# A change to a kernel

A Trainium2 kernel in raw Bass. Each change is traced through the code before it is run; then its result is given, and at the end why.

## The inputs

From the reference program:

~~~python
D_MODEL = 1024
BATCH = 1
SEQ = 256
DEPTH = 1
CHUNK = 64
D_MIX = D_MODEL
D_SSM = D_MIX // 2
SSM_GROUP = 16
N_SSM_GROUPS = D_SSM // SSM_GROUP
SSM_STATE = 64
D_ATT = D_MIX - D_SSM
HEAD_DIM = 64
N_HEADS = D_ATT // HEAD_DIM
Q_BLOCK = 128
N_EXPERTS = 64
TOP_K = 8
N_EXPERT_GROUPS = 8
TOPK_GROUPS = 4
D_EXPERT = 256
D_SHARED = 256
ROUTED_SCALE = 2.5
TOKEN_BLOCK = 128
EPS = 1e-6
DT_MIN = 1e-3
DT_MAX = 1e-1
LAMBDA_RE_MAX = -1e-4
kernel_name = "hymba_s5_stickbreak_moe_block"
_drawn_inputs = setup_inputs
def setup_inputs(seed: int = 0) -> dict:
    key = jax.random.key(seed)
    ks = jax.random.split(key, 32)
    f32 = jnp.float32
    L, G, P, H = DEPTH, N_SSM_GROUPS, SSM_STATE, SSM_GROUP
    nrm = lambda k, shape, s: jax.random.normal(k, shape, f32) * s
    gain = lambda k, shape: 1.0 + 0.01 * jax.random.normal(k, shape, f32)
    d_in = D_SSM + 3 * D_ATT
    return {
        "x": jax.random.normal(ks[0], (BATCH, SEQ, D_MODEL), f32),
        "g_mix": gain(ks[1], (L, D_MODEL)),
        "w_in": nrm(ks[2], (L, D_MODEL, d_in), D_MODEL ** -0.5),
        "lam_re": -0.5 + 0.01 * jax.random.normal(ks[3], (L, G, P), f32),
        "lam_im": jnp.pi * jnp.arange(P, dtype=f32)[None, None, :]
                  + 0.01 * jax.random.normal(ks[4], (L, G, P), f32),
        "b_re": nrm(ks[5], (L, G, P, H), (2.0 * H) ** -0.5),
        "b_im": nrm(ks[6], (L, G, P, H), (2.0 * H) ** -0.5),
        "c_re": nrm(ks[7], (L, G, H, P), (2.0 * P) ** -0.5),
        "c_im": nrm(ks[8], (L, G, H, P), (2.0 * P) ** -0.5),
        "d_skip": jax.random.normal(ks[9], (L, D_SSM), f32),
        "log_step": jax.random.uniform(ks[10], (L, G), f32, math.log(DT_MIN), math.log(DT_MAX)),
        "w_glu": nrm(ks[11], (L, D_SSM, D_SSM), D_SSM ** -0.5),
        "b_glu": nrm(ks[12], (L, D_SSM), 0.01),
        "g_q": gain(ks[13], (L, HEAD_DIM)),
        "g_k": gain(ks[14], (L, HEAD_DIM)),
        "g_out_ssm": gain(ks[15], (L, D_SSM)),
        "g_out_att": gain(ks[16], (L, D_ATT)),
        "w_out": nrm(ks[17], (L, D_MIX, D_MODEL), D_MIX ** -0.5),
        "g_ffn": gain(ks[18], (L, D_MODEL)),
        "w_router": nrm(ks[19], (L, D_MODEL, N_EXPERTS), D_MODEL ** -0.5),
        "router_bias": nrm(ks[20], (L, N_EXPERTS), 0.01),
        "e_w1": nrm(ks[21], (L, N_EXPERTS, D_MODEL, D_EXPERT), D_MODEL ** -0.5),
        "e_w3": nrm(ks[22], (L, N_EXPERTS, D_MODEL, D_EXPERT), D_MODEL ** -0.5),
        "e_w2": nrm(ks[23], (L, N_EXPERTS, D_EXPERT, D_MODEL), D_EXPERT ** -0.5),
        "s_w1": nrm(ks[24], (L, D_MODEL, D_SHARED), D_MODEL ** -0.5),
        "s_w3": nrm(ks[25], (L, D_MODEL, D_SHARED), D_MODEL ** -0.5),
        "s_w2": nrm(ks[26], (L, D_SHARED, D_MODEL), D_SHARED ** -0.5),
    }
def setup_inputs(seed=0):
    import zlib
    import numpy as np
    out = dict(_drawn_inputs(seed))
    spreads = {}
    factors = {}
    for name, (base, spread) in spreads.items():
        noise = np.random.default_rng([zlib.crc32(name.encode()), seed]).standard_normal(out[name].shape)
        drawn = base * np.exp(spread * noise) if base else spread * noise
        out[name] = __import__('jax').numpy.asarray(drawn.astype(out[name].dtype))
    for name, factor in factors.items():
        out[name] = (out[name] * factor).astype(out[name].dtype)
    return out
~~~

## The kernel

This version passes the check below. Parts that the changes do not touch are left out, as marked.

~~~python
from contextlib import ExitStack
import numpy as np
import concourse.bass as bass
from concourse import mybir
FP32 = mybir.dt.float32
BF16 = mybir.dt.bfloat16
I32 = mybir.dt.int32
ALU = mybir.AluOpType
ACT = mybir.ActivationFunctionType
AX = mybir.AxisListType
D = 1024
T = 256
DS = 512
KT = D // 128
G, P, H = 32, 64, 16
PR = G // 2
# ... lines 17 to 19 left out
E, TOPK, NG, GE, TOPG = 64, 8, 8, 8, 4
F = 256
# ... lines 22 to 27 left out
N_SMALL = 24
# ... lines 29 to 36 left out
N_AHEAD = 4
FIRST_PLAIN = (N_FIXED + PLAIN_AT) // EB + N_AHEAD
N_NORMAL = FIRST_PLAIN + N_PLAIN // EB
N_LAST = N_SMALL // EB - N_AHEAD
# ... lines 41 to 43 left out
         (6, 4, 5, 0), (1, 2, 3, 6), (4, 5), (0, 1, 2, 3), (6, 4, 5, 0),
         (1, 2, 3, 6), (4, 5, 0, 1), (2, 3, 6, 4))
AT2 = ((0, 1, 2, 3), (4, 5, 0, 1), (2, 3, 4, 5), (0, 1, 2, 3), (4, 5),
         (0, 1, 2, 3), (4, 5, 0, 1), (2, 3), (4, 5, 0, 1), (2, 3, 4, 5),
         (0, 1, 2, 3), (4, 5, 0, 1), (2, 3, 4, 5))
HOME13, HOME2 = (5, 0, 1, 2), (0, 1, 2, 3)
END13, END2 = ((3, 6, 4, 5), (0, 1, 2, 3)), ((4, 5, 0, 1), (2, 3, 4, 5))
assert N_LAST == 2 and N_FIRST == len(AT13) == len(AT2) and FIRST_PLAIN <= N_FIRST < N_NORMAL - 1
def times(rooms, s):
# ... lines 53 to 58 stand in the diff
TWO_PI = 2 * np.pi
PI_DOWN = 3.1415925
ROUND_MAGIC = 12582912.0
RSQRT_MAGIC = 1597463007.0
def two_pi_parts():
    parts, rest = [], TWO_PI
    for bits in (10, 10, 24):
        scale = 2.0 ** (bits - 1 - np.floor(np.log2(abs(rest))))
        part = float(np.round(rest * scale) / scale)
        parts.append(float(np.float32(part)))
        rest -= parts[-1]
    return parts
def build(nc, I, out):
    ctx = ExitStack()
    with ctx:
# ... lines 74 to 88 left out
        ps = [ctx.enter_context(nc.psum_tensor(f"bank{i}", [128, 512], FP32)) for i in range(8)]
# ... lines 90 to 114 left out
        bc_in = par(4 * PR * H)
        Braw, Ct = ([bc_in[:, PR * H * (2 * n + i):PR * H * (2 * n + i + 1)].rearrange("p (r h) -> p r h", r=PR)
# ... lines 117 to 157 left out
        PT = reg_d[:, 2048:2304].rearrange("p (a t) -> p a t", a=2)
        silu_o = [ry(F) for _ in range(2)]
        act_o = [ry(F) for _ in range(2)]
        actT = [ry(F).rearrange("p (j s) -> p j s", j=2) for _ in range(2)]
        actT_s = [ry(F).rearrange("p (j s) -> p j s", j=2) for _ in range(2)]
        w_in = wreg[:, :].rearrange("p (n k c) -> p n k c", n=4, k=KT)
        w_out = wreg[:, 0:8192].rearrange("p (k n) -> p k n", k=KT)
        w_glu = wreg[:, 8192:10240].rearrange("p (k n) -> p k n", k=4)
        sh13 = wreg[:, 10240:14336].rearrange("p (k n) -> p k n", k=KT)
        sh2 = wreg[:, 14336:16384].rearrange("p (j n) -> p j n", j=2)
        xTg = wreg[:, 0:2048].rearrange("p (k s) -> p k s", k=KT)
        y_s = reg_d[:, 0:2048].rearrange("p (a d) -> p a d", a=2)
        ringV = ring[:, :].rearrange("p (s w) -> p s w", s=4)
# ... lines 171 to 177 stand in the diff
            return slot2[s], w2_in[s], li * 16 + 16
        def rooms_of(before, loads, table, home, end=None):
            if end is not None:
                again = set(sum(table is AT13 and END13[:end] or table is AT2 and END2[:end] or (), ()))
                return [loads + (times(table, s) + LOADS_BEHIND - N_FIRST + 1) if s in home else times(table, s) + (s in again)
                        for s in (END13 if table is AT13 else END2)[end]], (END13 if table is AT13 else END2)[end]
            it = 0 if before is None else before + 1
            if isinstance(it, int) and it < N_FIRST:
# ... lines 186 to 228 left out
        iota_rank, wide_offs, unranked = sm(RANKED), sm(2 * N_WIDE), sm(1)
        experts = rx(RANKED).bitcast(I32)
        sorting = w_rt.rearrange("p k e -> p (k e)")
        selx = sorting[:, 0:RANKED]
        depth = sorting[:, RANKED:RANKED + MAX_EXTRA]
        offs = sorting[:, 256:256 + RANKED // 2].bitcast(BF16)
        tot = sorting[:, 384:384 + E]
        beats = gt_c.rearrange("p a i j -> p (a i j)")[0:E, 0:E]
# ... lines 237 to 243 stand in the diff
        v_done v_evac gq_ready qkT_done qkT_act
        Et_ready Bbar_ready G_ready E_done E_act K_done K_evac diag_ready T_zero T_dma V_done V_act VT_done S_ready
        z_done zc_ready e_ready ln_ready sp_ready L_ready zi_done w_ready wm_ready pv_done pv_act
        y5_done y5_gelu  yT_done yT_act yT_dve zg_done sig_ready sqs_ready ys_ready sso_done sso_evac
        opa_done oa_added ops_done h_ready h_part ssh_ready rsh_ready hs_ready hT_done hT_act hT_dve p1_ready rest_ready p2_ready parts_ready lg_done scores_ready mask_ready pos_done slots_ready pgT_done pgT_evac selx_ready
        extra_done route_ready P_ready PG_ready slots_copied rx_ready cnt_done first_done dve_chain pool_chain sh_part sh_up sh_silu sh_act sh_T sh_actT acc_added
        gath_done xa xd gt_done gm_act gm_dve up_done silu_done act_ready t_done actT_ready down_done
        y_act y_dve
        comb_mm out_done""".split()
        S = {n: sem(n) for n in names}
        w13_in = [sem(f"w13_in{s}") for s in range(len(room13))]
        w2_in = [sem(f"w2_in{s}") for s in range(len(room2))]
        def chunked(ap):
            return ap.rearrange("p (c q a) -> p a q c", q=4, a=2)
        def y_bank(a):
            return 2 + 2 * a
        out_v = out.rearrange("p (a d) -> p a d", a=2)
        accV = acc.rearrange("p (a d) -> p a d", a=2)
        block = ctx.enter_context(nc.Block())
        @block.sync
        def _(sp):
            sp.dma_start(first_in[:, :], I["first"]).then_inc(S["params_in"], 16)
            sp.dma_start(xT, I["x_turned"].rearrange("p (k t) -> p k t", k=KT)).then_inc(S["xT_in"], 16)
            wi = I["w_in"].rearrange("n p (k c) -> n p k c", k=KT)
            sp.dma_start(w_in[:, 0, 0:KT // 2], wi[0, :, 0:KT // 2]).then_inc(S["wu_lo"], 16)
            sp.dma_start(w_in[:, 0, KT // 2:KT], wi[0, :, KT // 2:KT]).then_inc(S["wu_hi"], 16)
            sp.dma_start(bc_in, I["bc"]).then_inc(S["bc_in"], 16)
            sp.dma_start(acc[:, :], I["x_chunks"]).then_inc(S["x_in"], 16)
            sp.dma_start(x_nat, I["x_rows"]).then_inc(S["nat_in"], 16)
            for n in (1, 2, 3):
                sp.dma_start(w_in[:, n], wi[n]).then_inc(S[("", "wq_in", "wk_in", "wv_in")[n]], 16)
            sp.wait_ge(S["qk_done"], 2)
            sp.dma_start(w_out, I["w_out"].rearrange("o (k p) n -> p (o k) n", k=KT)).then_inc(S["wo_in"], 16)
            sp.wait_ge(S["qk_done"], 4)
            sp.dma_start(w_glu, I["w_glu"].rearrange("o (k p) n -> p (o k) n", k=4)).then_inc(S["glu_in"], 16)
# ... lines 279 to 283 left out
            sp.dma_start(sh13, I["s_w13"].rearrange("p (k n) -> p k n", k=KT)).then_inc(S["sh_in"], 16)
            sp.dma_start(sh2, I["s_w2"].rearrange("o (p j) n -> (o p) j n", j=2)).then_inc(S["sh_in"], 16)
            w13v = I["e_w13"]
            w2v = I["e_w2"]
            def load13(s, e):
                sp.dma_start(room13[s], w13v[bass.ds(e, 1)].rearrange("o p w -> (o p) w")).then_inc(w13_in[s], 16)
            def load2(s, e):
                sp.dma_start(room2[s], w2v[bass.ds(e, 1)].rearrange("o p w -> (o p) w")).then_inc(w2_in[s], 16)
            def load_batch(experts_of, before):
# ... lines 293 to 296 left out
                sp.wait_ge(S["down_done"], before * 2 + 2)
                for e in range(EB):
                    load2(HOME2[e], experts_of[e])
            def load_end(one, two, plain):
# ... lines 301 to 307 left out
                sp.wait_ge(S["down_done"], N_FIRST * 2)
# ... lines 309 to 311 left out
                sp.wait_ge(S["down_done"], plain * 2 + 2)
                load2(0, one[2])
                load2(1, one[3])
                sp.wait_ge(S["up_done"], plain * NPAIR + 2)
                load13(1, two[1])
                load13(2, two[2])
                sp.wait_ge(S["up_done"], end * NPAIR + 2)
                w13 = w13v[bass.ds(two[3], 1)].rearrange("o p w -> (o p) w")
                sp.dma_start(room13[3][:, 0:2048], w13[:, 0:2048]).then_inc(S["last13_in"], 16)
                sp.dma_start(room13[3][:, 2048:4096], w13[:, 2048:4096]).then_inc(w13_in[3], 16)
# ... lines 322 to 332 stand in the diff
                return [expert(at + step * s) for s in range(EB)]
            sp.wait_ge(S["y5_done"], 2)
            sp.wait_ge(S["zi_done"], NH)
            for s in range(EB):
                load13(s, s)
            for s in range(EB):
                load2(s, s)
            load2(4, EB)
            sp.wait_ge(S["zg_done"], 4)
            sp.dma_start(w_rt, I["w_router"].rearrange("o (p k) e -> (o p) k e", k=KT)).then_inc(S["wr_in"], 16)
            sp.dma_start(bias_bc, I["router_bias"].to_broadcast([128, E])).then_inc(S["bias_in"], 16)
            sp.wait_ge(S["opa_done"], 4)
            sp.dma_start(room13[6][:, 2048:4096], w13v[EB, :, 2048:4096]).then_inc(S["pair_in"], 16)
            sp.dma_start(room13[5][:, 1024:2048], w13v[EB + 2, :, 1024:2048]).then_inc(S["fifth_in"], 16)
            sp.wait_ge(S["ops_done"], 4)
            sp.dma_start(room13[6][:, 0:2048], w13v[EB, :, 0:2048]).then_inc(w13_in[6], 16)
            sp.dma_start(room13[5][:, 0:1024], w13v[EB + 2, :, 0:1024]).then_inc(S["fifth_in"], 16)
            sp.wait_ge(S["sh_part"], 1)
            sp.dma_start(room13[4][:, 0:2048], w13v[EB + 1, :, 0:2048]).then_inc(S["pair_in"], 16)
            sp.wait_ge(S["sh_part"], 2)
            sp.dma_start(room13[4][:, 2048:3072], w13v[EB + 1, :, 2048:3072]).then_inc(S["pair_in"], 16)
# ... lines 354 to 358 left out
            sp.wait_ge(S["up_part"], 1)
            sp.dma_start(room13[0][:, 0:2048], w13v[EB + 3, :, 0:2048]).then_inc(S["part_in"], 16)
# ... lines 361 to 371 left out
            sp.wait_ge(S["down_done"], 2)
# ... lines 373 to 384 left out
            sp.wait_ge(S["down_done"], 4)
# ... lines 386 to 391 left out
            sp.wait_ge(S["down_done"], 6)
# ... lines 393 to 399 left out
            sp.wait_ge(S["down_done"], 6)
# ... lines 401 to 410 left out
            sp.wait_ge(S["down_done"], 8)
# ... lines 412 to 424 left out
            sp.wait_ge(S["down_done"], 10)
            load2(4, e0)
            load2(5, e1)
            sp.wait_ge(S["down_done"], 12)
# ... lines 429 to 434 left out
            sp.wait_ge(S["down_done"], 12)
# ... lines 436 to 445 left out
            sp.wait_ge(S["down_done"], 14)
# ... lines 447 to 459 left out
            sp.wait_ge(S["down_done"], 16)
            load2(2, e0)
            load2(3, e1)
            sp.wait_ge(S["down_done"], 18)
# ... lines 464 to 473 left out
            sp.wait_ge(S["down_done"], 18)
            load2(0, e0)
            load2(1, e1)
            sp.wait_ge(S["down_done"], 20)
# ... lines 478 to 487 left out
            sp.wait_ge(S["down_done"], 20)
            load2(4, e0)
            load2(5, e1)
            sp.wait_ge(S["down_done"], 22)
# ... lines 492 to 501 left out
            sp.wait_ge(S["down_done"], 22)
            load2(2, e0)
            load2(3, e1)
            sp.wait_ge(S["down_done"], 24)
# ... lines 506 to 515 left out
            sp.wait_ge(S["down_done"], 24)
            load2(0, e0)
            load2(1, e1)
            sp.wait_ge(S["down_done"], 26)
            load2(2, e2)
            load2(3, e3)
            x_before = sp.value_load(n_before[0:1, :], min_val=N_NORMAL - 2, max_val=N_NORMAL - 2 + MAX_FULL)
            with sp.Fori(N_FIRST, x_before + 1) as before:
                load_batch(listed(before * EB + (EB + PLAIN_AT - FIRST_PLAIN * EB)), before)
# ... lines 525 to 533 stand in the diff
            def step(ins):
                n[0] += 1
                ins.then_inc(S["pool_chain"], 1)
                pool.wait_ge(S["pool_chain"], n[0])
            step(nc.gpsimd.memset(ident[:, :], 0.0))
            nc.gpsimd.affine_select(out=ident[:, :], in_=ident[:, :], compare_op=ALU.not_equal, fill=1.0,
                                    base=0, pattern=[[-1, 128]], channel_multiplier=1).then_inc(S["ident_ready"], 1)
            nc.gpsimd.memset(Tm, 0.0).then_inc(S["T_zero"], 1)
            step(nc.gpsimd.memset(negtri[:, :], -1.0))
# ... lines 543 to 584 left out
        def _(pe):
            def mm(out_, lhsT, rhs, start=True, stop=True, **kw):
                return nc.tensor.matmul(out_, lhsT, rhs, start=start, stop=stop, **kw)
            for a in range(2):
                for k in range(KT):
                    if a == 0:
                        pe.wait_ge(S["xC_odd"] if k % 2 else S["xC_even"], k // 2 + 1)
                        if k % (KT // 2) == 0:
                            pe.wait_ge(S["wu_hi"] if k else S["wu_lo"], 16)
                    last = mm(ps[a][:, :], hnC[:, k, 128 * a:128 * a + 128], w_in[:, 0, k, :], k == 0, k == KT - 1)
                last.then_inc(S["u_done"], 1)
            def project_qk(n, halves):
                pe.wait_ge(S[("", "wq_in", "wk_in")[n]], 16)
# ... lines 598 to 638 left out
            for n in range(4):
                for i in range(2):
                    for m in range(4):
                        for half in range(2):
                            rows = slice(64 * half, 64 * half + 64)
# ... lines 644 to 646 left out
            pe.wait_ge(S["wv_in"], 16)
# ... lines 648 to 650 left out
            for n in (0, 2, 1, 3):
                for m in range(2):
                    for a in range(2):
                        c0 = 512 * (n // 2) + 128 * (2 * (n % 2) + m)
                        last = nc.tensor.transpose(ps[2 + n][:, 256 * m + 128 * a:256 * m + 128 * a + 128],
                                                   qk[:, a, c0:c0 + 128], ident[:, :])
                last.then_inc(S["qkT_done"], 1)
            def scores_of_pair(m):
                if m >= 2:
                    pe.wait_ge(S["w_ready"], 2 * m - 2)
                for a in range(2):
                    for i in range(2):
                        rows, z = slice(64 * i, 64 * i + 64), ps[2 + (2 * m + i) % 4]
# ... lines 664 to 674 left out
            def values_of_pair(m):
# ... lines 676 to 681 left out
                for a in range(2):
                    for i in range(2):
                        h, rows = 2 * m + i, slice(64 * i, 64 * i + 64)
# ... lines 685 to 690 left out
            def s5_output_pair(n):
# ... lines 692 to 695 left out
                for w, st in enumerate((Sr, Si)):
                    for q in range(4):
                        r = 4 * q + n
                        for i in range(2):
                            rows = slice(64 * i, 64 * i + 64)
# ... lines 701 to 734 left out
            pe.wait_ge(S["wo_in"], 16)
            def project_attention(a):
                for hf in range(2):
                    for k in range(4):
                        last = mm(ps[2 + 2 * a + hf][:, :], mixT[:, 4 + k, 128 * a:128 * a + 128],
                                  w_out[:, 4 + k, 512 * hf:512 * hf + 512], k == 0, k == 3)
                        if a == 0 and hf == 0:
# ... lines 742 to 750 left out
            pe.wait_ge(S["glu_in"], 16)
# ... lines 752 to 761 left out
            def project_state(a, hf):
                n = (0, 1, 7, 6)[2 * a + hf]
                if n == 7:
                    pe.wait_ge(S["sso_evac"], 1)
                for k in range(4):
                    last = mm(ps[n][:, :], mixT[:, k, 128 * a:128 * a + 128],
                              w_out[:, k, 512 * hf:512 * hf + 512], k == 0, k == 3)
                    if a == 0 and hf == 0:
                        sums_of_squares(sqs, 0, k)
                last.then_inc(S["ops_done"], 1)
            def turn_h(a):
                pe.wait_ge(S["h_ready"], a + 1)
                av = acc[:, D * a:D * a + D].rearrange("p (m k) -> p k m", k=KT)
# ... lines 775 to 783 left out
            def shared_up(a, ks):
# ... lines 785 to 788 left out
                elif a == 1 and k in (3, 5):
# ... lines 790 to 795 left out
            pe.wait_ge(S["wr_in"], 16)
# ... lines 797 to 799 left out
            pe.wait_ge(S["sh_in"], 32)
# ... lines 801 to 819 left out
            for w, t in enumerate((pos[:, 0, 0:E], pos[:, 1, 0:E], gate[:, 0, 0:E], gate[:, 1, 0:E])):
# ... lines 821 to 870 left out
            def up(it, p, before, kind, loads=None):
                li, slots = rooms_of(before, loads, AT13, HOME13)
                w13, arrived, count = zip(*(weights13(li[2 * p + i], slots[2 * p + i]) for i in range(2)))
                for i in range(2):
                    pe.wait_ge(arrived[i], count[i])
                if isinstance(before, int) and before == 0 and p == 0:
                    pe.wait_ge(S["pair_in"], 48)
                if isinstance(before, int) and before == 0 and p == 1:
                    pe.wait_ge(S["fifth_in"], 32)
                    pe.wait_ge(S["part_in"], 16)
                for k in range(KT):
                    for i in range(2):
                        e = 2 * p + i
                        if kind == "small":
                            rows, bank = slice(32 * e, 32 * e + 32), ps[0]
                        else:
                            rows, bank = slice(64 * i, 64 * i + 64), ps[p]
                        last = mm(bank[rows, :], xTg[:, k, 32 * e:32 * e + 32] if kind == "small" else xTg[:, k, 64 * e:64 * e + 64],
                                  w13[i][:, k, :], k == 0, k == KT - 1)
                    if before is None and p == 0 and k == KT // 2 - 1:
                        last.then_inc(S["up_part"], 1)
                last.then_inc(S["up_done"], 1)
            def up_all(it, before, loads=None, end=None):
                li, slots = rooms_of(before, loads, AT13, HOME13, end)
                w13, arrived, count = zip(*(weights13(li[e], slots[e]) for e in range(EB)))
                for e in range(EB):
                    if end != 1 or slots[e] != 3:
                        pe.wait_ge(arrived[e], count[e])
                    else:
                        pe.wait_ge(S["last13_in"], 16)
                for k in range(KT):
                    if k == KT // 2 and end == 1:
                        pe.wait_ge(arrived[3], count[3])
# ... lines 904 to 913 left out
            def down(it, a, before, kind, loads=None, end=None):
                li, slots = rooms_of(before, loads, AT2, HOME2, end)
                w2, arrived, landed = zip(*(weights2(li[i], slots[i]) for i in range(EB)))
                if a == 0:
                    pe.wait_ge(S["actT_ready"], it * NPAIR + NPAIR)
                    for e in range(EB):
                        pe.wait_ge(arrived[e], landed[e])
                for hf in range(2):
                    for j in range(2):
                        for e in range(EB):
                            if kind == "small":
                                t = actT[0][:, j, 32 * e:32 * e + 32]
                            else:
# ... lines 927 to 933 stand in the diff
                for a in range(2):
                    nc.tensor.transpose(ps[6 + a][:, 0:128], PG[:, a], ident[:, :]).then_inc(S["gt_done"], 1)
            def combine(it, kind, shared=False):
                for a in range(2):
                    pe.wait_ge(S["y_act"], it * 2 + (a + 1))
                    pe.wait_ge(S["y_dve"], it * 2 + (a + 1))
                    for hf in range(2):
                        bank = ps[y_bank(a) + hf]
                        if shared:
                            pe.wait_ge(S["sh_actT"], 2)
                            for j in range(2):
                                mm(bank[:, :], actT_s[a][:, j, :], sh2[:, j, 512 * hf:512 * hf + 512], j == 0, False)
                        mm(bank[:, :], PT[:, a, :], y_s[:, 0 if kind == "small" else a, 512 * hf:512 * hf + 512],
                           not shared, True).then_inc(S["comb_mm"], 1)
            def down_and_combine_last(it, before, loads):
# ... lines 949 to 968 stand in the diff
                pe.wait_ge(S["xa"], it * 2 + 2)
                pe.wait_ge(S["xd"], it * 2 + 2)
                if kind == "small":
                    combine(before, was, shared)
                    turn_slots(it, kind)
                    up_all(it, before, loads, end)
                else:
                    up(it, 0, before, kind, loads)
# ... lines 977 to 998 left out
                if then is None:
                    pe.wait_ge(S["acc_added"], before * 4 + 4)
                    down_and_combine_last(it, before, loads)
                    return
                for a in range(1 if kind == "small" else 2):
                    if before is None and a == 1:
                        pe.wait_ge(S["route_ready"], 1)
                    elif before is not None:
                        pe.wait_ge(S["acc_added"], before * 4 + (2 * a + 2))
# ... lines 1008 to 1013 left out
            x_before = pe.value_load(n_before[0:1, :], min_val=N_NORMAL - 2, max_val=N_NORMAL - 2 + MAX_FULL)
            x_loads = pe.value_load(n_loads[0:1, :], min_val=N_NORMAL - 2 - LOADS_BEHIND,
                                    max_val=N_NORMAL - 2 - LOADS_BEHIND + MAX_FULL)
            with pe.Fori(N_FIRST - 1, x_before) as before:
                batch(before, loads=before - LOADS_BEHIND)
            batch(x_before, then="small", loads=x_loads)
            batch(x_before + 1, "small", then="small", shared=True, loads=x_loads + 1, end=0)
            batch(x_before + 2, "small", "small", None, loads=x_loads + 1, end=1)
        @block.scalar
        def _(act):
            def copy(out_, in_, scale=1.0):
                return nc.scalar.activation(out_, in_, ACT.Copy, scale=scale)
            act.dma_start(dT[0:H, :], I["d_skip"]).then_inc(S["d_in"], 16)
            act.wait_ge(S["params_in"], 16)
# ... lines 1028 to 1031 left out
            act.wait_ge(S["xT_in"], 16)
            for k in range(1, KT, 2):
                copy(hnC[:, k, :], xT[:, k, :], scale=g_mix[:, k:k + 1]).then_inc(S["xC_odd"], 1)
# ... lines 1035 to 1037 left out
            for i, (arrived, rows, square) in enumerate((("x_in", acc, reg_b), ("nat_in", x_nat, x_nat))):
                act.wait_ge(S[arrived], 16)
                for a in range(2):
                    nc.scalar.activation(square[:, D * a:D * a + D], rows[:, D * a:D * a + D], ACT.Square,
# ... lines 1042 to 1044 left out
            def evac_u(a):
                act.wait_ge(S["u_done"], a + 1)
                copy(uvv[:, a], ps[a][:, :].rearrange("p (g h) -> p g h", g=G), scale=rsx[:, a:a + 1]).then_inc(S["u_evac"], 1)
            evac_u(0)
            evac_u(1)
            def evac_qk(n):
                for a in range(2):
# ... lines 1052 to 1054 left out
                    copy(qk[:, a, 512 * n:512 * n + 512], bank[:, :], scale=rs_nat[:, a:a + 1]).then_inc(S["qk_evac"], 1)
            def evac_v(a):
                act.wait_ge(S["v_done"], a + 1)
                copy(v[:, a, :], ps[6 + a][:, :], scale=rs_nat[:, a:a + 1]).then_inc(S["v_evac"], 1)
            evac_qk(0)
            for n in range(8):
                act.wait_ge(S["E_done"], n + 1)
                copy(Em[:, 512 * n:512 * n + 512], ps[(0, 1, 6, 7)[n % 4]][:, :]).then_inc(S["E_act"], 1)
            act.wait_ge(S["U_ready"], 1)
            for b in range(2):
                act.wait_ge(S["V_done"], b + 1)
                copy(Vs[:, 512 * b:512 * b + 512], ps[b][:, :]).then_inc(S["V_act"], 1)
            evac_qk(1)
            for half in range(2):
                act.wait_ge(S["K_done"], half + 1)
                for m in range(4):
                    copy(Kv[:, 2 * m + half:G:8, :],
# ... lines 1072 to 1074 left out
            for i, n in enumerate((0, 2, 1, 3)):
# ... lines 1076 to 1078 left out
                copy(t[:, m:m + 2, :], ps[2 + n][:, :].rearrange("p (m t) -> p m t", m=2), scale=g).then_inc(S["qkT_act"], 1)
# ... lines 1080 to 1089 left out
            def evac_pv(m):
# ... lines 1091 to 1093 left out
                copy(mixT[:, 4 + m, :].rearrange("p (a q c) -> p a q c", a=2, q=4), src, scale=g_oa[:, m:m + 1]).then_inc(S["pv_act"], 1)
# ... lines 1095 to 1115 left out
            copy(mixV[:, 0], ps[0][:, :].rearrange("p (q m c) -> p q m c", q=4, m=4)).then_inc(S["yT_act"], 1)
# ... lines 1117 to 1120 left out
            for a in range(2):
                act.wait_ge(S["h_ready"], 1 + a)
                nc.scalar.activation(reg_b[:, D * a:D * a + D], acc[:, D * a:D * a + D], ACT.Square,
                                     accum_out=ssx[:, a:a + 1]).then_inc(S["ssh_ready"], 1)
                act.wait_ge(S["hT_done"], a + 1)
                for k in range(4, KT):
                    last = copy(hT[:, k, 128 * a:128 * a + 128], ps[3 + 2 * a][:, 128 * (k - 4):128 * (k - 4) + 128],
# ... lines 1128 to 1135 left out
            copy(parts[0], hs).then_inc(S["p1_ready"], 1)
# ... lines 1137 to 1140 left out
            copy(pgT[:, 0:4, :], ps[7][0:E, :].rearrange("p (w t) -> p w t", w=4))
            copy(pgT[:, 4, :], ps[2][0:E, 0:128]).then_inc(S["pgT_evac"], 1)
            shared_silu(0)
            shared_silu(1)
            def gathered(g, n, small=False):
                act.wait_ge(S["gath_done"], g * 4 + (2 * n + 1))
                w = 128 if small else 256
                for k in (4 * n, 4 * n + 1):
                    last = copy(xTg[:, k, 0:w], ps[6][:, 256 * (k % 2):256 * (k % 2) + w], scale=g_ffn[:, k:k + 1])
# ... lines 1150 to 1153 left out
            def turned(it, p, by=1):
                act.wait_ge(S["t_done"], it * NPAIR + (p + 1))
                copy(actT[p], ps[p][:, 0:256].rearrange("p (j s) -> p j s", j=2)).then_inc(S["actT_ready"], by)
            def y_out(it, a, by=1):
                act.wait_ge(S["down_done"], it * 2 + (a + 1))
                copy(y_s[:, a, 0:512], ps[y_bank(a)][:, :]).then_inc(S["y_act"], by)
# ... lines 1160 to 1162 left out
            copy(parts[1], rest).then_inc(S["p2_ready"], 1)
            for a in range(2):
                act.wait_ge(S["sh_T"], a + 1)
                copy(actT_s[a], ps[2 + a][:, 0:256].rearrange("p (j s) -> p j s", j=2)).then_inc(S["sh_actT"], 1)
            def slots_out(it):
                act.wait_ge(S["gt_done"], it * 2 + 1)
                copy(PT[:, 0, :], ps[6][:, 0:128]).then_inc(S["gm_act"], 1)
            def batch(it, kind="plain", then="plain"):
# ... lines 1171 to 1174 left out
                else:
                    silu(it, 0)
                    slots_out(it)
                    silu(it, 1)
                turned(it, 0, by)
                if then is not None:
                    gathered(it + 1, 0, then == "small")
                if kind != "small":
                    turned(it, 1)
# ... lines 1184 to 1192 stand in the diff
                    y_out(it, 1)
            batch(0)
            act.wait_ge(S["route_ready"], 1)
            x_before = act.value_load(n_before[0:1, :], min_val=N_NORMAL - 2, max_val=N_NORMAL - 2 + MAX_FULL)
            for it in range(1, N_FIRST):
                batch(it, FIRST_BATCHES[it], FIRST_BATCHES[it + 1] if it + 1 < N_FIRST else "plain")
            with act.Fori(N_FIRST, x_before + 1) as it:
                batch(it)
            batch(x_before + 1, then="small")
# ... lines 1202 to 1209 stand in the diff
            def step(ins):
                n[0] += 1
                ins.then_inc(S["dve_chain"], 1)
                dve.wait_ge(S["dve_chain"], n[0])
            def tt(out_, a, b, op):
                return nc.vector.tensor_tensor(out_, a, b, op)
            def ts(out_, a, s1, op0, s2=None, op1=ALU.bypass):
                return nc.vector.tensor_scalar(out_, a, s1, s2, op0, op1)
            def stt(out_, a, s1, b, op0, op1):
                return nc.vector.scalar_tensor_tensor(out=out_, in0=a, scalar=s1, in1=b, op0=op0, op1=op1)
            def rsqrt_of_mean(ss, w, count):
                m, y, t = nm[:, 0:w], ny[:, 0:w], nt[:, 0:w]
                step(ts(m, ss, 1.0 / count, ALU.mult, EPS, ALU.add))
                ts(nh[:, 0:w], m, -0.5, ALU.mult)
                step(ts(y.bitcast(I32), m.bitcast(I32), -0.5, ALU.mult, RSQRT_MAGIC, ALU.add))
                for _ in range(3):
                    step(tt(t, y, y, ALU.mult))
                    step(tt(t, t, nh[:, 0:w], ALU.mult))
                    step(stt(y, t, 1.5, y, ALU.add, ALU.mult))
                return y
            def cmul(outs, x, y, tmps, done=step):
# ... lines 1231 to 1236 left out
                done(tt(outs[1], tc, td, ALU.add))
            nc.vector.memset(negones[:, :], -1.0)
            nc.vector.memset(ones_col, 1.0).then_inc(S["ones_ready"], 1)
            dve.wait_ge(S["params_in"], 16)
# ... lines 1241 to 1245 left out
            step(ts(t1, th, 1.0 / TWO_PI, ALU.mult, ROUND_MAGIC, ALU.add))
            step(ts(t1, t1, ROUND_MAGIC, ALU.subtract))
            for part in two_pi_parts():
                step(stt(th, t1, -part, th, ALU.mult, ALU.add))
            ts(th, th, PI_DOWN, ALU.min, -PI_DOWN, ALU.max).then_inc(S["th_ready"], 1)
            dve.wait_ge(S["xT_in"], 16)
# ... lines 1252 to 1255 left out
            step(ts(cosv, cosv, -2.0, ALU.mult, 1.0, ALU.add))
            tt(lbr, mag, cosv, ALU.mult)
            step(tt(lbi, mag, sinv, ALU.mult))
            ts(t1, lbr, -1.0, ALU.add)
            tt(t2, lr, lr, ALU.mult)
            step(tt(t3, li, li, ALU.mult))
            step(tt(t2, t2, t3, ALU.add))
# ... lines 1263 to 1265 left out
            step(tt(t2, t2, t3, ALU.add))
# ... lines 1267 to 1274 left out
            dve.wait_ge(S["bc_in"], 16)
# ... lines 1276 to 1287 left out
            def products(outs, mats, powers, count, negative, between=None):
# ... lines 1289 to 1305 left out
                return tt(of[1], of[1], flat, ALU.add)
            def token_scales():
                dve.wait_ge(S["ssx_ready"], 4)
                y = rsqrt_of_mean(ssx, 4, D)
# ... lines 1310 to 1331 left out
            dve.wait_ge(S["d_in"], 16)
# ... lines 1333 to 1335 left out
            for a in range(2):
                last = nc.vector.tensor_reduce(ssqk[:, 16 * a:16 * a + 16], sqtmp[:, 1024 * a:1024 * a + 1024].rearrange("p (h d) -> p h d", d=DH),
                                        AX.X, ALU.add)
# ... lines 1339 to 1349 left out
            def scan_turn():
# ... lines 1351 to 1357 left out
                tt(s3[0], s3[0], s3[1], ALU.add)
# ... lines 1359 to 1362 left out
            def scan_piece(n):
                if n == 0:
                    nc.vector.tensor_tensor_scan(scan_t[1], scan_t[6], scan_t[0], 0.0, ALU.mult, ALU.add)
                elif n == 1:
                    step(nc.vector.tensor_tensor_scan(scan_t[3], scan_t[6], scan_t[2], 0.0, ALU.mult, ALU.add))
                elif n == 2:
                    tt(s3[0][:, :, 0:w_], g_r, Rw[0], ALU.mult)
                elif n == 3:
                    tt(s3[2][:, :, 0:w_], g_i, Rw[1], ALU.mult)
                elif n == 4:
                    tt(s3[6][:, :, 0:w_], g_r, Rw[1], ALU.mult)
                elif n == 5:
# ... lines 1375 to 1377 left out
                elif n == 6:
                    tt(s3[4][:, :, 1:C], s3[0][:, :, 0:w_], s3[2][:, :, 0:w_], ALU.subtract)
                elif n == 7:
                    tt(s3[5][:, :, 1:C], s3[6][:, :, 0:w_], s3[7][:, :, 0:w_], ALU.add).then_inc(S["S_ready"], 1)
            dve.wait_ge(S["K_evac"], 8)
            tt(Kv[:, :, 0:H], Kv[:, :, 0:H], Kdiag, ALU.add).then_inc(S["diag_ready"], 1)
# ... lines 1384 to 1396 left out
            for h in range(NH):
# ... lines 1398 to 1403 left out
                elif 2 <= h < 5:
# ... lines 1405 to 1410 left out
            def add_projection(a, hf, bank, col):
                part = acc[:, D * a + 512 * hf:D * a + 512 * hf + 512]
                return stt(part, bank[:, :], rso[:, col + a:col + a + 1], part, ALU.mult, ALU.add)
            def add_attention(a):
                for hf in range(2):
                    dve.wait_ge(S["opa_done"], 2 * a + hf + 1)
                    last = add_projection(a, hf, ps[2 + 2 * a + hf], 2)
# ... lines 1418 to 1436 left out
            def add_state(a, hf):
                dve.wait_ge(S["ops_done"], 2 * a + hf + 1)
                return add_projection(a, hf, ps[(0, 1, 7, 6)[2 * a + hf]], 0)
# ... lines 1440 to 1444 left out
            def scale_h(a):
                dve.wait_ge(S["ssh_ready"], a + 1)
                y = rsqrt_of_mean(ssx[:, a:a + 1], 1, D)
                nc.vector.tensor_copy(rsh[:, a:a + 1], y).then_inc(S["rsh_ready"], 1)
                ts(hs[:, a], acc[:, D * a:D * a + D].rearrange("p (m k) -> p k m", k=KT), y, ALU.mult).then_inc(S["hs_ready"], 1)
# ... lines 1450 to 1460 left out
            dve.wait_ge(S["bias_in"], 16)
            step(tt(biased, scores, bias_bc.unsqueeze(1).to_broadcast([128, 2, E]), ALU.add))
# ... lines 1463 to 1466 left out
            step(tt(gs, m8[:, :, :, 0], m8[:, :, :, 1], ALU.add))
# ... lines 1468 to 1473 left out
            step(tt(gt_c, gt_c, eq_c, ALU.add))
            step(nc.vector.tensor_reduce(rk1, gt_c, AX.X, ALU.add))
            step(ts(gmask, rk1, float(TOPG), ALU.is_lt))
            step(ts(rk1, gmask, -1.0, ALU.add, BIG, ALU.mult))
# ... lines 1478 to 1480 left out
            step(tt(s4, s4, rk1.unsqueeze(3).to_broadcast([128, 2, NG, GE]), ALU.add))
# ... lines 1482 to 1487 left out
            step(nc.vector.tensor_reduce(gsum, gate_r, AX.X, ALU.add))
# ... lines 1489 to 1492 left out
            stt(pos[:, :, 0:E], ps[6][:, 0:2 * E].rearrange("p (a e) -> p a e", a=2), 1.0, mask, ALU.add, ALU.mult)
            stt(tot, ps[6][:, 192:192 + E], 1.0, mask[:, 1], ALU.add, ALU.mult).then_inc(S["slots_ready"], 1)
# ... lines 1495 to 1512 left out
            c = slice(0, E)
            def rank_experts():
# ... lines 1515 to 1517 left out
                step(tt(cnt[c, :], cnt2[c, 0:1], cnt2[c, 1:2], ALU.add))
# ... lines 1519 to 1522 left out
                step(tt(beats, beats, ties, ALU.add))
                step(nc.vector.tensor_reduce(rank[c, :], beats[:, N_FIXED:E], AX.X, ALU.add))
                step(tt(rank[c, :], rank[c, :], unranked[c, :], ALU.add))
# ... lines 1526 to 1529 left out
                ts(depth0[c, :], wide[c, :], 1.0, ALU.add)
# ... lines 1531 to 1533 left out
                for full in range(SLOTS, T // 2, SLOTS):
                    step(stt(more[c, :], most[c, :], float(full), more[c, :], ALU.is_gt, ALU.add))
                nc.vector.tensor_copy(more_b[c, :], more[c, :]).then_inc(S["cnt_done"], 1)
                ts(selx[c, :], iota_rank[c, :], rank[c, :], ALU.is_equal)
                step(ts(lone[c, :], lone[c, :], -1.0, ALU.mult, 1.0, ALU.add))
            def choose_items():
                dve.wait_ge(S["first_done"], 1)
                nc.vector.tensor_copy(first[c, :], ps[5][c, 508:509])
                step(ts(n_full, ps[5][:, 509:510], 1.0 / EB, ALU.mult, 0.5 - 0.5 / EB, ALU.add))
                step(ts(n_full, n_full, ROUND_MAGIC, ALU.add))
                step(ts(n_full, n_full, ROUND_MAGIC, ALU.subtract))
                ts(n_before, n_full, float(N_NORMAL - 2), ALU.add)
                ts(n_loads, n_full, float(N_NORMAL - 2 - LOADS_BEHIND), ALU.add)
# ... lines 1547 to 1552 left out
                step(ts(depth[c, :], depth[c, :], depth0[c, :], ALU.add, -float(SLOTS), ALU.mult))
# ... lines 1554 to 1586 left out
            def y_out(it, a, by=1):
                dve.wait_ge(S["down_done"], it * 2 + (a + 1))
                nc.vector.tensor_copy(y_s[:, a, 512:1024], ps[y_bank(a) + 1][:, :]).then_inc(S["y_dve"], by)
            def slots_out(it):
                dve.wait_ge(S["gt_done"], it * 2 + 2)
                nc.vector.tensor_copy(PT[:, 1, :], ps[7][:, 0:128]).then_inc(S["gm_dve"], 1)
            def add_batch(it, added, order=(0, 1, 2, 3)):
                if added is not None:
                    dve.wait_ge(S["acc_added"], added)
                for n, c in enumerate(order):
                    dve.wait_ge(S["comb_mm"], it * 4 + (n + 1))
                    part = acc[:, 512 * c:512 * c + 512]
                    tt(part, part, ps[2 + c][:, :], ALU.add).then_inc(S["acc_added"], 1)
            def batch(before, kind="plain", then="plain", at=None):
# ... lines 1601 to 1606 left out
                elif isinstance(before, int) and before == 0:
                    add_batch(before, None)
                else:
                    add_batch(before, before * 4)
# ... lines 1611 to 1630 left out
            batch(None, at=first_at[1])
            x_before = dve.value_load(n_before[0:1, :], min_val=N_NORMAL - 2, max_val=N_NORMAL - 2 + MAX_FULL)
            for it in range(1, N_FIRST):
                batch(it - 1, FIRST_BATCHES[it], FIRST_BATCHES[it + 1] if it + 1 < N_FIRST else "plain", first_at[it + 1])
            small_at = N_FIXED + SMALL_AT + N_AHEAD * EB
            with dve.Fori(N_FIRST - 1, x_before) as before:
                batch(before, at=before * EB + (2 * EB + N_FIXED + PLAIN_AT - FIRST_PLAIN * EB))
            batch(x_before, then="small", at=small_at)
# ... lines 1639 to 1645 stand in the diff
    from concourse import mybir as _mybir
    from concourse.bass_utils import run_bass_kernel_spmd as _run
    nc = _bacc.Bacc("TRN2", target_bir_lowering=False, num_devices=1, dynamic_dma_scratch_size=1024)
    get = lambda name: _np.asarray(inputs[name])
    rows = lambda names: _np.concatenate([get(n).reshape(-1, 128, KT, F) for n in names], axis=3).reshape(-1, 128, 2 * KT * F)
    x = get("x").reshape(C, 4, 2, 128, KT)
    by_state = lambda w: w.reshape(PR, 128, -1).transpose(1, 0, 2).reshape(128, -1)
    columns = lambda name: get(name).reshape(-1, 128).T
    half_gain = lambda name: _np.tile(get(name).reshape(DH, 1), (2, 1))
    laid = {
        "x_turned": x.transpose(3, 4, 2, 1, 0).reshape(128, KT * T),
        "x_chunks": x.transpose(1, 0, 2, 3, 4).reshape(128, 2 * D),
        "x_rows": get("x").reshape(2, 128, D).transpose(1, 0, 2).reshape(128, 2 * D),
        "w_in": get("w_in").reshape(128, KT, 4, 512).transpose(2, 0, 1, 3).reshape(4, 128, KT * 512),
        "bc": _np.concatenate([by_state(get(name)) for name in ("b_re", "b_im")] +
                              [by_state(get(name).reshape(G, H, P).transpose(0, 2, 1)) for name in ("c_re", "c_im")], axis=1),
        "d_skip": get("d_skip").reshape(G, H).T,
        "first": _np.concatenate([get("g_mix").reshape(128, KT), get("g_ffn").reshape(128, KT), columns("g_out_ssm"),
                                  columns("g_out_att"), columns("b_glu"), half_gain("g_q"), half_gain("g_k"),
                                  by_state(get("lam_re")), by_state(get("lam_im")),
                                  by_state(_np.repeat(get("log_step").reshape(G, 1), P, axis=1))], axis=1),
# ... lines 1667 to 1673 stand in the diff
    for name in laid:
        a = _np.ascontiguousarray(laid[name])
        arrays[f"in_{name}"] = a
        args[name] = nc.dram_tensor(f"in_{name}", a.shape, _mybir.dt.from_np(a.dtype), kind="ExternalInput").ap()
    out = nc.dram_tensor("out_h", (128, 2 * D), FP32, kind="ExternalOutput").ap()
    build(nc, args, out)
    r = _run(nc, [arrays], core_ids=[0])
    return r.results[0]["out_h"].reshape(4, C, 2, D).transpose(1, 0, 2, 3).reshape(1, T, D)
~~~

## The check

Each version is built for the chip and then run in the instruction-level simulator with its race detector on. The run must end, and the outputs must be finite and agree with the reference within bounds. A version can fail by a data race, a semaphore race, a deadlock, NaN or inf, wrong values, a read of memory that it has not written, or a refusal by the build. The simulator fills memory that was never written with NaN and refuses most reads of bytes that still belong to an earlier tile.

## Change 1, to the kernel above

~~~diff
--- before.py
+++ after.py
@@ -53,6 +53,7 @@
     return sum(s in r for r in rooms)
 LOADS_BEHIND = N_FIRST - 1 - min([times(AT13, s) for s in HOME13] + [times(AT2, s) for s in HOME2])
 MAX_FULL = MAX_EXTRA // EB
+LAST_COLUMNS = ((0, 512), (512, 768), (768, 1024))
 EPS = 1e-6
 ROUTED_SCALE = 2.5
 BIG = 3.0e38
@@ -171,7 +172,7 @@
         room13 = [ringV[:, s, 0:4096] for s in range(4)] + [wreg[:, 10240:14336], reg_ab[:, :], wreg[:, 2048:6144]]
         room2 = [ringV[:, s, 4096:6144] for s in range(4)] + [side[:, 0:2048], wreg[:, 8192:10240]]
         slot13 = [w.rearrange("p (k n) -> p k n", k=KT) for w in room13]
-        slot2 = [w.rearrange("p (f j n) -> p f j n", f=2, j=2) for w in room2]
+        slot2 = [w.rearrange("p (q j n) -> p q j n", q=4, j=2) for w in room2]
         def weights13(li, s):
             return slot13[s], w13_in[s], li * 16 + 16
         def weights2(li, s):
@@ -237,7 +238,7 @@
         ties = eq_c.rearrange("p a i j -> p (a i j)")[0:E, 0:E]
         pos_b, gate_b = sm(2 * EB), sm(2 * EB)
         pos_b, gate_b = (w.rearrange("p (a e) -> p a e", a=2) for w in (pos_b, gate_b))
-        names = """xT_in x_in nat_in params_in d_in bc_in wu_lo wu_hi wq_in wk_in wv_in wo_in glu_in last13_in last_in sh_in pair_in fifth_in part_in up_part wr_in bias_in
+        names = """xT_in x_in nat_in params_in d_in bc_in wu_lo wu_hi wq_in wk_in wv_in wo_in glu_in last13_in last_in last_third_in sh_in pair_in fifth_in part_in up_part wr_in bias_in
         rsx_ready ident_ready negtri_ready iota_ready trib_ready onesb_ready lower_ready
         ones_ready ssx_ready xC_even xC_odd xT_ready
         step_ready a_ready th_ready exps_ready u_done u_evac U_ready qk_done qk_evac qk_normed
@@ -322,11 +323,11 @@
                 load2(2, two[0])
                 load2(3, two[1])
                 sp.wait_ge(S["down_done"], end * 2 + 2)
-                for hf in range(2):
+                for n, (c0, c1) in enumerate(LAST_COLUMNS):
                     for s, e in ((4, two[2]), (5, two[3])):
-                        w = slice(1024 * hf, 1024 * hf + 1024)
+                        w = slice(2 * c0, 2 * c1)
                         sp.dma_start(room2[s][:, w], w2v[bass.ds(e, 1)].rearrange("o p w -> (o p) w")[:, w]).then_inc(
-                            S["last_in"] if hf == 0 else w2_in[s], 16)
+                            (S["last_in"], S["last_third_in"], w2_in[s])[n], 16)
             def expert(at):
                 return sp.value_load(experts[0:1, bass.ds(at, 1)], min_val=0, max_val=E - 1)
             def listed(at, step=1):
@@ -525,9 +526,11 @@
             load_end(listed(SMALL_AT + N_AHEAD * EB), listed(SMALL_AT + N_AHEAD * EB + EB), x_before + 1)
             sp.wait_ge(S["acc_added"], (x_before + (N_LAST + 1)) * 4 + 2)
             sp.dma_start(out_v[:, :, 0:512], accV[:, :, 0:512]).then_inc(S["out_done"], 16)
-            sp.wait_ge(S["acc_added"], (x_before + (N_LAST + 2)) * 4)
-            sp.dma_start(out_v[0:64, :, 512:D], accV[0:64, :, 512:D]).then_inc(S["out_done"], 16)
-            sp.wait_ge(S["out_done"], 48)
+            sp.wait_ge(S["acc_added"], (x_before + (N_LAST + 1)) * 4 + 4)
+            sp.dma_start(out_v[:, :, 512:768], accV[:, :, 512:768]).then_inc(S["out_done"], 16)
+            sp.wait_ge(S["acc_added"], (x_before + (N_LAST + 1)) * 4 + 6)
+            sp.dma_start(out_v[0:64, :, 768:D], accV[0:64, :, 768:D]).then_inc(S["out_done"], 16)
+            sp.wait_ge(S["out_done"], 64)
         @block.gpsimd
         def _(pool):
             n = [0]
@@ -927,7 +930,7 @@
                                 c0 = 64 * (e % 2) + SLOTS * a
                                 t = actT[e // 2][:, j, c0:c0 + SLOTS]
                             last = mm(ps[y_bank(a) + hf][32 * e:32 * e + 32, :], t,
-                                      w2[e][:, hf, j, :], j == 0, j == 1)
+                                      w2[e][:, 2 * hf:2 * hf + 2, j, :], j == 0, j == 1)
                 last.then_inc(S["down_done"], 2 if kind == "small" else 1)
             def turn_slots(it, kind):
                 pe.wait_ge(S["PG_ready"], it + 1)
@@ -949,20 +952,25 @@
                 li, slots = rooms_of(before, loads, AT2, HOME2, 1)
                 w2, arrived, landed = zip(*(weights2(li[i], slots[i]) for i in range(EB)))
                 pe.wait_ge(S["actT_ready"], it * NPAIR + NPAIR)
-                for hf in range(2):
-                    for e in range(2 * hf, 2 * hf + 2):
-                        pe.wait_ge(arrived[e], landed[e])
-                    if hf == 0:
+                for n, (c0, c1) in enumerate(LAST_COLUMNS):
+                    if n == 0:
+                        pe.wait_ge(arrived[0], landed[0])
+                        pe.wait_ge(arrived[1], landed[1])
                         pe.wait_ge(S["last_in"], 32)
+                    elif n == 1:
+                        pe.wait_ge(S["last_third_in"], 32)
+                    else:
+                        pe.wait_ge(arrived[2], landed[2])
+                        pe.wait_ge(arrived[3], landed[3])
                     for j in range(2):
                         for e in range(EB):
-                            last = mm(ps[y_bank(0) + hf][32 * e:32 * e + 32, :], actT[0][:, j, 32 * e:32 * e + 32],
-                                      w2[e][:, hf, j, :], j == 0, j == 1)
+                            last = mm(ps[(0, 1, 6)[n]][32 * e:32 * e + 32, 0:c1 - c0], actT[0][:, j, 32 * e:32 * e + 32],
+                                      w2[e][:, c0 // 256:c1 // 256, j, :], j == 0, j == 1)
                     last.then_inc(S["down_done"], 1)
-                for hf in range(2):
-                    pe.wait_ge(S["y_act"], it * 2 + (hf + 1))
+                for n, (c0, c1) in enumerate(LAST_COLUMNS):
+                    pe.wait_ge(S["y_act"], it * 2 + (n + 1))
                     for a in range(2):
-                        mm(ps[y_bank(a) + hf][:, :], PT[:, a, :], y_s[:, 0, 512 * hf:512 * hf + 512]).then_inc(S["comb_mm"], 1)
+                        mm(ps[y_bank(a) + c0 // 512][:, c0 % 512:c0 % 512 + c1 - c0], PT[:, a, :], y_s[:, 0, c0:c1]).then_inc(S["comb_mm"], 1)
             def batch(before, kind="plain", was="plain", then="plain", shared=False, loads=None, end=None):
                 it = 0 if before is None else before + 1
                 small = then == "small"
@@ -1184,9 +1192,9 @@
                 if then is not None:
                     gathered(it + 1, 1, then == "small")
                 if then is None:
-                    for hf in range(2):
-                        act.wait_ge(S["down_done"], it * 2 + (hf + 1))
-                        copy(y_s[:, 0, 512 * hf:512 * hf + 512], ps[y_bank(0) + hf][:, :]).then_inc(S["y_act"], 1)
+                    for n, (c0, c1) in enumerate(LAST_COLUMNS):
+                        act.wait_ge(S["down_done"], it * 2 + (n + 1))
+                        copy(y_s[:, 0, c0:c1], ps[(0, 1, 6)[n]][:, 0:c1 - c0]).then_inc(S["y_act"], 1)
                     return
                 y_out(it, 0, by)
                 if kind != "small":
@@ -1202,8 +1210,8 @@
             with act.Fori(2, N_LAST + 1) as s:
                 batch(x_before + s, "small", "small")
             batch(x_before + (N_LAST + 1), "small", None)
-            act.wait_ge(S["acc_added"], (x_before + (N_LAST + 2)) * 4)
-            act.dma_start(out_v[64:128, :, 512:D], accV[64:128, :, 512:D]).then_inc(S["out_done"], 16)
+            act.wait_ge(S["acc_added"], (x_before + (N_LAST + 1)) * 4 + 6)
+            act.dma_start(out_v[64:128, :, 768:D], accV[64:128, :, 768:D]).then_inc(S["out_done"], 16)
         @block.vector
         def _(dve):
             n = [0]
@@ -1639,7 +1647,13 @@
             with dve.Fori(1, N_LAST) as s:
                 batch(x_before + s, "small", "small", s * EB + small_at)
             batch(x_before + N_LAST, "small", None)
-            add_batch(x_before + (N_LAST + 1), (x_before + (N_LAST + 1)) * 4, (0, 2, 1, 3))
+            it = x_before + (N_LAST + 1)
+            dve.wait_ge(S["acc_added"], it * 4)
+            for n, (c0, c1) in enumerate(LAST_COLUMNS):
+                for a in range(2):
+                    dve.wait_ge(S["comb_mm"], it * 4 + (2 * n + a + 1))
+                    part = accV[:, a, c0:c1]
+                    tt(part, part, ps[y_bank(a) + c0 // 512][:, c0 % 512:c0 % 512 + c1 - c0], ALU.add).then_inc(S["acc_added"], 1)
 def kernel(**inputs):
     import numpy as _np
     import concourse.bacc as _bacc
@@ -1667,7 +1681,7 @@
         "e_w13": rows(("e_w1", "e_w3")),
         "s_w13": rows(("s_w1", "s_w3"))[0],
     }
-    laid["e_w2"] = _np.asarray(inputs["e_w2"]).reshape(E, 128, 2, 2, 512).transpose(0, 1, 3, 2, 4).reshape(E, 128, 2048)
+    laid["e_w2"] = _np.asarray(inputs["e_w2"]).reshape(E, 128, 2, 4, 256).transpose(0, 1, 3, 2, 4).reshape(E, 128, 2048)
     for name in ("w_glu", "w_out", "w_router", "router_bias", "s_w2"):
         laid[name] = inputs[name]
     arrays, args = {}, {}
~~~

### Trace

1. The diff in order.
- Constant: `LAST_COLUMNS` gives three column ranges, of widths 512, 256 and 256.
- `slot2`: view of each 2048-wide room changes from (f=2, j=2, n=512) to (q=4, j=2, n=256).
- Names: one new semaphore, `last_third_in`.
- Sync, `load_end`: rooms 4 and 5 load in three pieces, signalling `last_in`, `last_third_in`, `w2_in[s]`.
- Sync, tail: three output DMAs, with thresholds on `acc_added`; `out_done` 64.
- Tensor, `down`: rhs becomes a [128, 2, 256] view.
- Tensor, last batch: down products in banks 0, 1, 6; combine into banks 2..5; `down_done` +3, `y_act` 3 waits, `comb_mm` +6.
- Scalar: three copies into `y_s`; output DMA of rows 64:128, columns 768:1024.
- Vector: six additions into `accV`, `acc_added` +6.
- Host: `e_w2` laid out as (q, j, n).

2. Layout of w2. The host reshapes to (E, 128, j=2, q=4, n=256), then transposes to (p, q, j, n). The offset is 512q + 256j + n. `slot2` reads exactly that. For `down`, hf=1 takes q 2:4, that is model columns 512..1023, 512 elements in two runs of 256 with step 512. Output `ps[...][32 * e:32 * e + 32, :]` has 512 columns, one bank. The partition comes from dim 0 alone, and later dims step inside the row, so the operand is legal. The counts agree at 512; a rank difference between output and rhs carries no printed rule against it.

3. Load pieces. `w = slice(2 * c0, 2 * c1)` gives 0:1024, 1024:1536, 1536:2048, which are q 0:2, 2:3, 3:4. The consumer uses `c0 // 256:c1 // 256`: 0:2, 2:3, 3:4. These match. Is a piece read early? n=0 waits `last_in` 32 (two DMAs of 16, the full sum) and the counts for rooms 2 and 3, from `END2[1] = (2, 3, 4, 5)`. n=1 waits `last_third_in` 32. n=2 waits `arrived[2]` and `arrived[3]`, rooms 4 and 5. `w2_in[4]` and `w2_in[5]` each still get one increment of 16 from this load, so `landed` keeps its meaning. Each partial sum is a full one, so no intermediate value of a DMA semaphore is used.

4. Counters in the last batch. Let it = x_before + N_LAST + 1 = x_before + 3. `down_done` gets it*2+1, +2, +3; Scalar waits for these with n+1. `y_act` reaches +3 and Tensor waits for +1, +2, +3. `comb_mm` in order (n, a) is 1..6, and Vector waits `2 * n + a + 1` = 1..6. `acc_added` starts from it*4 and goes to +6. No printed later wait uses the old totals: Sync's wait `end * 2 + 2` belongs to an earlier batch. No missing increment and so no deadlock appears.

5. Output DMAs. After +2, both a of columns 0:512 are final, after +4 columns 512:768, after +6 columns 768:1024. Thresholds 2, 4, 6 match. Of columns 768:1024, rows 0:64 go from Sync and rows 64:128 from Scalar. `out_done` receives 16 from each of four DMAs, 64, the value awaited. The ranges are disjoint and cover the whole output.

6. Banks 0, 1 and 6 for the down products: are earlier readers done? Bank 0 held the small up output and the transposed activations; `turned` reads `ps[p]` and then raises `actT_ready`, for which `pe.wait_ge(S["actT_ready"], it * NPAIR + NPAIR)` waits. Bank 6 held gathers (`xa` awaited) and the slot transpose, read by `slots_out` on Scalar. The order of `slots_out` and `turned` in the small branch lies partly in omitted lines 1171 to 1174, so this is left open. Bank 1's last earlier use also lies partly in omitted lines. Neither can carry a finding.

7. Between themselves, the three down groups lie in three banks: Scalar copies bank 0 while Tensor writes bank 1, then bank 1 against bank 6. No bank is shared. At n=0 the combine writes banks 2 and 4; the wait `acc_added` at `before * 4 + 4` cleared their previous readers, and likewise banks 3 and 5.

8. The combine of the narrower pieces. Target is `ps[y_bank(a) + c0 // 512][:, c0 % 512:c0 % 512 + c1 - c0]`:
- n=0: a=0 bank 2, a=1 bank 4, columns 0:512.
- n=1: a=0 bank 3, a=1 bank 5, columns 0:256.
- n=2: a=0 bank 3, a=1 bank 5, columns 256:512.
So two successive pieces share a bank on all 128 partitions. Does anything hold Tensor's n=2 write to bank 3 until Vector has read n=1's part of bank 3? Vector reads `ps[3][:, 0:256]` once `comb_mm` is it*4+3. Tensor's only wait before the n=2 write is `pe.wait_ge(S["y_act"], it * 2 + 3)`. That value comes from Scalar's copy of bank 6, which waited on `down_done` +3, raised by Tensor. The chain is Tensor → Scalar → Tensor; Vector is nowhere in it. No `acc_added` wait stands in this loop.

9. Can they meet in time? Vector must finish four PSUM additions in order: bank 2 and bank 4 at 512 columns, then bank 3 and bank 5 at 256. Each 512-column one costs about 0.5 µs or more. Scalar's copy of 256 columns for n=2 may already be finished while Vector is on the n=0 additions. Tensor's n=2 write to bank 3 or 5 can then fall in Vector's read of the same bank. The columns are disjoint, but the Trainium skill's PSUM page states that two engines on one bank and one quadrant collide whatever the addresses, and that the guard must be by bank × quadrant. In the earlier code each bank had one write followed by one read in this phase, with hf=1 in banks 3 and 5 alone, so this pairing is new.

10. Would data be wrong apart from the collision? The n=2 matmul has start=True, which clears the written bits of bank 3 but not the data. The n=1 group was complete, so its values stay for Vector. Numerically the columns are right; only the concurrent access is at fault.

11. Remaining: `y_s` pieces are written by Scalar alone and read after their own `y_act`. The printed semaphore lists stay under the 256 on the core, of which some are reserved, with one more name.

12. Weighing. Layout, counts and output coverage all close. The one fault that follows from printed lines is Tensor's write of banks 3 and 5 at n=2, unordered with Vector's reads of the same banks at n=1. It should be reported as a PSUM bank conflict; the remaining doubt is whether disjoint columns are excused by the detector.

Verdict before the run: it fails with a data race (chance of passing: 27 in 100).

### Result

The version failed with a data race.

~~~text
PsumBankConflict: PSUM bank conflict (core 0): DVE READ(bank3) and the earlier PE WRITE(bank3) both use PSUM bank 3, partitions 0-31, and nothing orders them: the earlier instruction is PE instruction #2465 and engine DVE is only synchronized with PE instructions through #2463.
Prior Instruction I-4541 :  PE Matmult wait:S[y_act]>=R[PE_tmp_4538] out=[dt.float32@bank3_set+256:[[512, 128], [1, 256]]] in=[dt.float32@reg_d_set+768:[[2304, 128], [1, 256]], dt.float32@reg_d_set+2048:[[2304, 128], [1, 128]]] start_tensor_calc=True stop_tensor_calc=True tile_size=(128, 128) tile_position=(0, 0)  update:S[comb_mm]++1
Current Instruction I-6410 : DVE TensorTensor wait:S[comb_mm]>=R[DVE_tmp_6407] out=[dt.float32@acc_set+512:[[2048, 128], [1, 256]]] in=[dt.float32@acc_set+512:[[2048, 128], [1, 256]], dt.float32@bank3_set:[[512, 128], [1, 256]]] op=AluOpType.add  update:S[acc_added]++1
~~~

## Trying a fix

Step 8 found it: PE I-4541 (#2465) is the n=2, a=0 product at bank3+256, DVE I-6410 the n=1 read, synchronized through #2463. The last piece needs banks without a pending Vector read; 0 and 1 are already released by `y_act`, unlike 3 and 5.

~~~diff
--- before.py
+++ after.py
@@ -971,5 +971,5 @@
                     pe.wait_ge(S["y_act"], it * 2 + (n + 1))
                     for a in range(2):
-                        mm(ps[y_bank(a) + c0 // 512][:, c0 % 512:c0 % 512 + c1 - c0], PT[:, a, :], y_s[:, 0, c0:c1]).then_inc(S["comb_mm"], 1)
+                        mm(ps[a if n == 2 else y_bank(a) + c0 // 512][:, c0 % 512:c0 % 512 + c1 - c0], PT[:, a, :], y_s[:, 0, c0:c1]).then_inc(S["comb_mm"], 1)
             def batch(before, kind="plain", was="plain", then="plain", shared=False, loads=None, end=None):
                 it = 0 if before is None else before + 1
@@ -1654,5 +1654,5 @@
                     dve.wait_ge(S["comb_mm"], it * 4 + (2 * n + a + 1))
                     part = accV[:, a, c0:c1]
-                    tt(part, part, ps[y_bank(a) + c0 // 512][:, c0 % 512:c0 % 512 + c1 - c0], ALU.add).then_inc(S["acc_added"], 1)
+                    tt(part, part, ps[a if n == 2 else y_bank(a) + c0 // 512][:, c0 % 512:c0 % 512 + c1 - c0], ALU.add).then_inc(S["acc_added"], 1)
 def kernel(**inputs):
     import numpy as _np
~~~

The n=2 products go to banks 0 and 1 after `y_act` reaches it*2+3, so Scalar's copies of both down products are complete. Vector reads the same banks only after `comb_mm` +5 and +6. Banks 3 and 5 then have one write and one read each in this phase. All counts stay the same, and no PSUM is added. The remaining risk is a later conflict, in the last additions or output DMAs, which the stopped run never reached. Chance of passing: 90 in 100.

The patched version passed the check.

The pass confirms that the reported conflict is gone and that the later additions and output DMAs, which the stopped run never reached, hold in the simulator; the patched version was not run on a chip. The patch cures the fault: the `y_act` wait already in the loop releases banks 0 and 1, so no wait is added and all three pieces stay. The same edit moves the `a=1` product out of bank 5, which no run tested alone.

## Why change 1 failed

The rule is on the Trainium skill's PSUM page: accesses by two engines are guarded by bank and quadrant, and disjoint columns do not help. Before the change, the last batch's down products went to banks 2 and 3, and the `y_act` waits held the combine products until Scalar had copied them. Each of the four combine banks then took one combine product and gave Vector one read. Vector's reads for the batch before were covered by the `acc_added` wait ahead of the down products, so no further wait on Vector was needed.

A chip would be exposed too: that page measures a Tensor write against a Vector read in one bank and quadrant as raising `PSUM_COLLISION`, with mostly wrong data for the reader. This kernel was not run on a chip.

The trace in hindsight. Step 8 decided it: it listed the target banks per piece and found Vector absent from the Tensor, Scalar, Tensor chain. Step 9 supplied the bank rule. The message names the pair in bank 3; the pair in bank 5 follows from the same lines, but the run stopped before reporting it.

Step 6 left the earlier users of banks 1 and 6 open, because they rest partly on left-out lines. The patched version still writes its second and third down products there and passes, so in the simulator both reuses are ordered. Step 2 accepted the operand of differing rank partly because no printed rule forbade it. The failing version reached simulation, which settles the build, and the pass settles the values. The doubt in step 12 about disjoint columns is settled by the message.

To carry over. When an output piece is split so that two matmul results land in different columns of one PSUM bank, check that the second write and the other engine's read of the first are ordered wherever they share a bank and quadrant. The write may wait for the read, the read may wait for both writes, or the second result may go to another bank whose accesses are already ordered, as in the patch. A wait on the engine that produced the operand does not order another engine that reads the result, unless the producer had itself waited for that read.
